# A change to a kernel

A Trainium2 kernel in raw Bass. Each change is traced through the code before it is run; then its result is given, and at the end why.

## The inputs

From the reference program:

~~~python
D_MODEL = 1024
BATCH = 1
SEQ = 512
DEPTH = 1
GRID_W = 64
HEAD_DIM = 64
ATTN_HEADS = 8
ATTN_KV_HEADS = 2
ATTN_GROUP = ATTN_HEADS // ATTN_KV_HEADS
ROPE_THETA = 10000.0
Q_BLOCK = 128
HGRN_HEADS = 8
HGRN_KEY_DIM = 64
HGRN_VAL_DIM = 64
HGRN_CHUNK = 32
ATTN_WIDTH = ATTN_HEADS * HEAD_DIM
KV_WIDTH = ATTN_KV_HEADS * HEAD_DIM
HGRN_KW = HGRN_HEADS * HGRN_KEY_DIM
HGRN_VW = HGRN_HEADS * HGRN_VAL_DIM
D_FF = 2816
NORM_EPS = 1e-6
IN_SPLITS = (ATTN_WIDTH, KV_WIDTH, KV_WIDTH, HGRN_KW, HGRN_KW, HGRN_KW, HGRN_VW, HGRN_VW, D_MODEL, D_MODEL)
IN_WIDTH = 3 * KV_WIDTH + ATTN_WIDTH - KV_WIDTH + 3 * HGRN_KW + 2 * HGRN_VW + 2 * D_MODEL
kernel_name = "hybrid_gqa_axial_hgrn2_macaron"
_drawn_inputs = setup_inputs
def setup_inputs(seed: int = 0) -> dict:
    key = jax.random.key(seed)
    ks = jax.random.split(key, 20)
    f32 = jnp.float32
    def w(k, shape, fan_in):
        return jax.random.normal(k, shape, f32) * (fan_in ** -0.5)
    def gain(k, shape):
        return 1.0 + 0.02 * jax.random.normal(k, shape, f32)
    return {
        "x": jax.random.normal(ks[0], (BATCH, SEQ, D_MODEL), f32),
        "ffn1_norm_g": gain(ks[1], (DEPTH, D_MODEL)),
        "ffn1_w_gate": w(ks[2], (DEPTH, D_MODEL, D_FF), D_MODEL),
        "ffn1_w_up": w(ks[3], (DEPTH, D_MODEL, D_FF), D_MODEL),
        "ffn1_w_down": w(ks[4], (DEPTH, D_FF, D_MODEL), D_FF),
        "mix_norm_g": gain(ks[5], (DEPTH, D_MODEL)),
        "w_in": w(ks[6], (DEPTH, D_MODEL, IN_WIDTH), D_MODEL),
        "q_norm_g": gain(ks[7], (DEPTH, HEAD_DIM)),
        "k_norm_g": gain(ks[8], (DEPTH, HEAD_DIM)),
        "hgrn_lb_logits": 0.1 * jax.random.normal(ks[9], (2, DEPTH + 1, HGRN_KW), f32),
        "hgrn_out_norm_g": gain(ks[10], (DEPTH, HGRN_VW)),
        "w_branch_attn": w(ks[11], (DEPTH, ATTN_WIDTH, D_MODEL), ATTN_WIDTH),
        "w_branch_hgrn": w(ks[12], (DEPTH, HGRN_VW, D_MODEL), HGRN_VW),
        "w_out": w(ks[13], (DEPTH, D_MODEL, D_MODEL), D_MODEL),
        "ffn2_norm_g": gain(ks[14], (DEPTH, D_MODEL)),
        "ffn2_w_gate": w(ks[15], (DEPTH, D_MODEL, D_FF), D_MODEL),
        "ffn2_w_up": w(ks[16], (DEPTH, D_MODEL, D_FF), D_MODEL),
        "ffn2_w_down": w(ks[17], (DEPTH, D_FF, D_MODEL), D_FF),
        "final_norm_g": gain(ks[18], (D_MODEL,)),
    }
def setup_inputs(seed=0):
    import zlib
    import numpy as np
    out = dict(_drawn_inputs(seed))
    spreads = {}
    factors = {'ffn1_norm_g': 5.869,
     'mix_norm_g': 5.759,
     'q_norm_g': 8.0,
     'k_norm_g': 8.0,
     'hgrn_lb_logits': 8.0,
     'hgrn_out_norm_g': 8.0,
     'ffn2_norm_g': 7.548,
     'final_norm_g': 2.91}
    for name, (base, spread) in spreads.items():
        noise = np.random.default_rng([zlib.crc32(name.encode()), seed]).standard_normal(out[name].shape)
        drawn = base * np.exp(spread * noise) if base else spread * noise
        out[name] = __import__('jax').numpy.asarray(drawn.astype(out[name].dtype))
    for name, factor in factors.items():
        out[name] = (out[name] * factor).astype(out[name].dtype)
    return out
~~~

## The kernel

This version passes the check below. Parts that the changes do not touch are left out, as marked.

~~~python
from contextlib import ExitStack
import numpy as np
import concourse.bass as bass
from concourse import mybir
F32 = mybir.dt.float32
F32R = mybir.dt.float32r
I32 = mybir.dt.int32
U32 = mybir.dt.uint32
ALU = mybir.AluOpType
ACT = mybir.ActivationFunctionType
AX = mybir.AxisListType
P = 128
D, S, FF = 1024, 512, 2816
HD = 64
NH, NKV = 8, 2
HH = 8
CHUNK = 32
SUPER = 2 * CHUNK
NSUP = S // SUPER
EPS = 1e-6
ROOT_D = D ** -0.5
KT = D // P
FT = FF // P
ST = S // P
# ... lines 25 to 27 left out
PAIRS = HH // 2
# ... lines 29 to 40 left out
V_TILES = {i: w for w, i in enumerate(i for i, (kind, _) in enumerate(PROJ) if kind in ("av", "hi"))}
# ... lines 42 to 46 left out
TILES = 2 * PAIRS
SCRATCH = 2048
ITEMS = 4 * ST
MIX_CONSTS = [("cos", S), ("sin", S), ("keep", S), ("mask", 2 * SUPER), ("head_mean", P)]
MIX_COLS = sum(w for _, w in MIX_CONSTS)
def build(nc, xT_in, up1, down1, proj, gates, branch, wout, up2, down2, mix_const, small_const, gains, gain_row, lb_logits, x_spill, out):
    with ExitStack() as ctx:
        def sb(name, shape, dt=F32):
            return ctx.enter_context(nc.sbuf_tensor(name, shape, dt))
        def sem(name):
            return ctx.enter_context(nc.semaphore(name))
        small = sb("small", [P, 2 * P])
        ones, ident = small[:, 0:P], small[:, P:2 * P]
# ... lines 60 to 66 left out
        tok_sum = sb("tok_sum", [P, ST, 2])
        tok_b, tok_v, tok_y, tok_t = (sb(n, [P, ST]) for n in ("tok_b", "tok_v", "tok_y", "tok_t"))
# ... lines 69 to 84 left out
        def at(name, kib, shape, dt=F32):
            n = 4 * int(np.prod(shape[1:]))
            assert kib * 1024 + n <= REGION, name
            return nc.alloc_sbuf_tensor_at(name, shape, dt, offset=region_at + int(kib * 1024))
        assert ffn_words * 4 <= 88 * 1024
        g_hi, g_lo = at("g_hi", 0, [P, FT, S], F32R), at("g_lo", 44, [P, FT, S], F32R)
        rs_t = at("rs_t", 94, [P, S])
        gn, sg, un = at("gn", 88, [P, S]), at("sg", 90, [P, S]), at("un", 92, [P, S])
        x_tok = at("x_tok", 94, [P, ST, D])
        out_gain = xT[:, 0:2, :].rearrange("p a b -> p (a b)")
        forget = at("forget", 0, [P, HH, S])
        yb = at("yb", 0, [P, 2 * PAIRS, S], F32R)
        ya_hi, ya_lo = at("ya_hi", 16, [P, 4, S], F32R), at("ya_lo", 24, [P, 4, S], F32R)
        hq, hgate = at("hq", 32, [P, 4, S]), at("hgate", 40, [P, 4, S])
        v_h = at("v_h", 48, [P, ST, S])
        consts = at("consts", 56, [P, MIX_COLS])
        c = {}
        col = 0
        for name, width in MIX_CONSTS:
            c[name] = consts[:, col:col + width]
            col += width
        qk = at("qk", 64, [P, 5, S])
        v_a = at("v_a", 74, [P, ST, P])
        prob = at("prob", 76, [P, 2, S])
        prob_t0 = nc.alloc_sbuf_tensor_at("prob_t0", [P, ST, 4, P], F32, offset=big_at + 2 * 4 * S)
        prob_t1 = [nc.alloc_sbuf_tensor_at("prob_t1a", [P, ST // 2, 4, P], F32, offset=big_at + 6 * 4 * S),
                   at("prob_t1b", 56, [P, ST // 2, 4, P])]
        q_cos = prob
        q_swap = [at("q_swap0", 16, [P, S]), at("q_swap1", 18, [P, S])]
        v_tmp = at("v_tmp", 85, [P, S])
        q_sq, q_ms, q_rs, q_t = (at(n, 87 + 2 * i, [P, S]) for i, n in enumerate(("q_sq", "q_ms", "q_rs", "q_t")))
        silu_tmp = [q_sq, q_ms, q_rs, q_t]
        k_in = [at("k_in0", 64, [P, S]), sq_sum]
        b_cum = [at("b_cum0", 66, [P, S]), at("b_cum1", 68, [P, S])]
        q_pad = [at("q_pad0", 78, [P, 7, S])[:, 0:7:6, :], xT[:, 6:8, :]]
        k_sc = [at("k_sc0", 70, [P, S]), at("k_sc1", 72, [P, S])]
# ... lines 121 to 127 stand in the diff
        decay = [at("decay0", 104, [P, S])[:], at("decay1", 106, [P, S])[:]]
        spare = at("spare", 108, [P, 1, S])
        o_ms, o_rs = at("o_ms", 92, [P, S]), at("o_rs", 94, [P, S])
        o_t = at("o_t", 56, [P, S])
        o_u = at("o_u", 58, [P, S])
        m_hi, m_lo = at("m_hi", 66, [P, KT, S], F32R), at("m_lo", 48, [P, KT, S], F32R)
        places = {"x": xT, "hq": hq, "hgate": hgate, "spare": spare, "k_in0": k_in[0][:].unsqueeze(1),
# ... lines 135 to 141 stand in the diff
        x_loaded = [sem(f"x_loaded{n}") for n in range(KT)]
        const_loaded, small_loaded, mix_loaded = sem("const_loaded"), sem("small_loaded"), sem("mix_loaded")
        hi_done, lo_done, unit_done = sem("hi_done"), sem("lo_done"), sem("unit_done")
        x_done, sq_done, sum_done = sem("x_done"), sem("sq_done"), sem("sum_done")
        hh_done, h_done, mean_done = sem("hh_done"), sem("h_done"), sem("mean_done")
        rv_done, rln_done, ry_done, rs_done = sem("rv_done"), sem("rln_done"), sem("ry_done"), sem("rs_done")
        gate_read, up_read, sig_done = sem("gate_read"), sem("up_read"), sem("sig_done")
        prod_done, act_done, ghi_done, glo_done = sem("prod_done"), sem("act_done"), sem("ghi_done"), sem("glo_done")
        dve_seq, act_seq, pool_seq = sem("dve_seq"), sem("act_seq"), sem("pool_seq")
        lb_loaded, lb_exp, lb_ready = sem("lb_loaded"), sem("lb_exp"), sem("lb_ready")
        proj_read = sem("proj_read")
        vt_done, vn_done = sem("vt_done"), sem("vn_done")
        qsq_done, qms_done, qeps_done, qr_done = sem("qsq_done"), sem("qms_done"), sem("qeps_done"), sem("qr_done")
        cos_done = sem("cos_done")
        qn_done, rope_done = sem("qn_done"), sem("rope_done")
        qswap_done = [sem(f"qswap_done{i}") for i in range(2)]
        s_done, nm_done, p_done, pt_done = sem("s_done"), sem("nm_done"), sem("p_done"), sem("pt_done")
        pta_done, ptb_done, pv_done = sem("pta_done"), sem("ptb_done"), sem("pv_done")
        inv_done, pn_done, yahi_done, yalo_done = sem("inv_done"), sem("pn_done"), sem("yahi_done"), sem("yalo_done")
        fs_done, sl_done, sil_done = sem("fs_done"), sem("sl_done"), sem("sil_done")
        k_done, lf_done, b_done = sem("k_done"), sem("lf_done"), sem("b_done")
        d1_done, edge_done = sem("d1_done"), sem("edge_done")
        fd_done, fac_done, kfar_done, qfar_done = sem("fd_done"), sem("fac_done"), sem("kfar_done"), sem("qfar_done")
        e5_done = sem("e5_done")
# ... lines 166 to 172 stand in the diff
        oeps_done, or_done, on_done, ybhi_done, yblo_done = (sem(n) for n in (
            "oeps_done", "or_done", "on_done", "ybhi_done", "yblo_done"))
        spilled, x_back, sgate_done = sem("spilled"), sem("x_back"), sem("sgate_done")
        br_read, m_done, mhi_done, mlo_done = sem("br_read"), sem("m_done"), sem("mhi_done"), sem("mlo_done")
        xt_done, xtok_done, grow_loaded = sem("xt_done"), sem("xtok_done"), sem("grow_loaded")
        tok_done, res_done, tsq_done, tgain_done = sem("tok_done"), sem("res_done"), sem("tsq_done"), sem("tgain_done")
        tv_done, tln_done, ty_done, trs_done = sem("tv_done"), sem("tln_done"), sem("ty_done"), sem("trs_done")
        out_dve, out_act, out_stored = sem("out_dve"), sem("out_act"), sem("out_stored")
        part_loaded = [[sem(f"part_loaded{i}{h}") for i in range(2)] for h in range(3)]
        first_hi, first_lo, warm_ready = sem("first_hi"), sem("first_lo"), sem("warm_ready")
        FIRST_UNITS, PARTS, PART, WARM, WARM_BANK = 2, 4, UW // 4, 11, 7
        PART_BEHIND = [1, 3, 4]
        RAW_CREDIT, W_CREDIT, BANK_CREDIT = RAW_SLOTS, W_SLOTS, 2
        head_rows = (slice(0, HD), slice(HD, P))
        block = ctx.enter_context(nc.Block())
        last = UNITS - 1
        @block.sync
        def _(sp):
            def x_part(n):
                sp.dma_start(xT[:, n, :], xT_in[:, n, :]).then_inc(x_loaded[n], 16)
            def weight_part(i, h):
                part = slice(PART * h, PART * (h + 1))
                done = raw_loaded[i] if h == PARTS - 1 else part_loaded[h][i]
                sp.dma_start(raw[:, i, part], up1[i, :, part]).then_inc(done, 16)
            sp.dma_start(gain[:], gains).then_inc(const_loaded, 16)
            x_part(0)
            x_part(2)
            weight_part(1, 1)
            x_part(4)
            for h in (2, 3):
# ... lines 203 to 230 left out
            for t in range(ST):
                if t < ST - 1:
# ... lines 233 to 236 left out
            sp.wait_ge(out_stored, 16 * 2 * ST)
        @block.gpsimd
        def _(pool):
# ... lines 240 to 250 left out
            for d in range(2):
                nc.gpsimd.memset(decay[d], 0.0).then_inc(zero_done, 1)
            for masked in sc_m:
                nc.gpsimd.memset(masked[:], 0.0).then_inc(zero_done, 1)
# ... lines 255 to 261 left out
            def spans(u):
# ... lines 263 to 267 left out
                shape = [P, NSUP, 2, 2]
                nc.gpsimd.tensor_tensor(span[:, u % 2, :, :, :].rearrange("p e n m -> p n e m"), ends.unsqueeze(3).to_broadcast(shape),
                                        mids.unsqueeze(2).to_broadcast(shape), ALU.subtract).then_inc(fd_done, 1)
            def query(u):
                pool.wait_ge(e1_done, u + 1)
                pool.wait_ge(sil_done, u // 2 + 1)
                nc.gpsimd.tensor_tensor(q_sc[:], q_sc[:], hq[:, u // 2, :], ALU.mult).then_inc(qs_done, 1)
                pool.wait_ge(qs_done, u + 1)
                pool.wait_ge(fac_done, u + 1)
                late = 1 - u % 2
                nc.gpsimd.tensor_tensor(kq_far[:, :, late, :], supers(q_sc[:])[:, :, CHUNK * late:CHUNK * (late + 1)],
                                        far_q[:, u % 2, :].unsqueeze(2).to_broadcast([P, NSUP, CHUNK]), ALU.mult).then_inc(qfar_done, 1)
            def key_to_end(u):
                pool.wait_ge(ks_done, u + 1)
                pool.wait_ge(fac_done, u + 1)
                if u == 0:
                    pool.wait_ge(pt_done, 2 * ITEMS)
                else:
                    pool.wait_ge(kt_done, u)
                by_chunk = lambda t: t.rearrange("p (m c) -> p m c", c=CHUNK)
                nc.gpsimd.tensor_tensor(by_chunk(k_end[:]), by_chunk(k_sc[u % 2][:]),
                                        growth[:, u % 2, 1 - u % 2, :, :].rearrange("p n m -> p (n m)").unsqueeze(2)
                                        .to_broadcast([P, 2 * NSUP, CHUNK]), ALU.mult).then_inc(ke_done, 1)
            def gate_outputs(t):
                pool.wait_ge(osq_done, t + 1)
                pool.wait_ge(sil_done, HH)
                nc.gpsimd.tensor_tensor(o_t[:], o_t[:], hgate[:, t, :], ALU.mult).then_inc(og_done, 1)
            pool.wait_ge(sil_done, HH)
            pool.wait_ge(pt_done, 2 * ITEMS)
            nc.gpsimd.memset(q_pad[0], 0.0).then_inc(pad_zeroed, 1)
            spans(0)
            query(0)
# ... lines 300 to 307 stand in the diff
            for u in range(TILES - 1):
                query(u + 1)
                key_to_end(u + 1)
                if u and u % 2 == 0:
                    gate_outputs(u // 2 - 1)
                if u + 2 < TILES:
                    spans(u + 2)
            gate_outputs(PAIRS - 1)
            pool.wait_ge(mean_done, 2)
            for n in range(KT):
                accumulate(n == 0, 16 + n)
            pool.wait_ge(grow_loaded, 16)
            for t in range(ST):
                pool.wait_ge(tsq_done, t + 1)
                nc.gpsimd.tensor_tensor(x_tok[:, t, 0:S], x_tok[:, t, 0:S], out_gain[:, 0:S], ALU.mult).then_inc(tgain_done, 1)
        @block.scalar
        def _(act):
            A = nc.scalar.activation
            for i in range(FIRST_UNITS):
                act.dma_start(raw[:, i, 0:PART], up1[i, :, 0:PART]).then_inc(part_loaded[0][i], 16)
            nc.scalar.preload_act_table_set("natural_log_exp_and_others")
            act.dma_start(xT[:, 1, :], xT_in[:, 1, :]).then_inc(x_loaded[1], 16)
            act.dma_start(raw[:, 0, PART:2 * PART], up1[0, :, PART:2 * PART]).then_inc(part_loaded[1][0], 16)
            act.dma_start(xT[:, 3, :], xT_in[:, 3, :]).then_inc(x_loaded[3], 16)
            act.sem_inc(unit_done, W_CREDIT)
            act.sem_inc(hi_done, FIRST_UNITS)
            def split_hi(cst, it=0, width=None):
                if isinstance(it, int):
                    if cst + 4 * it > last:
                        return
                    width = WIDTH[cst + 4 * it]
                act.wait_ge(raw_loaded[cst % 2], 16 * (cst // 2 + 1) + 32 * it)
                act.wait_ge(unit_done, cst + 1 + 4 * it)
                A(w_hi[:, cst % 4, 0:width], raw[:, cst % 2, 0:width], ACT.Copy).then_inc(hi_done, 1)
            def x_tile(r, it, q, split):
# ... lines 343 to 347 left out
                if split:
                    A(h_hi[:, n, :], xT[:, n, :], ACT.Copy,
                      scale=gain[:, bass.ds(8 * r + n, 1)]).then_inc(hh_done, 1)
            def x_to_tokens(groups):
                for g in groups:
                    act.wait_ge(xt_done, g + 1)
                    A(x_tok[:, g // 2, S * (g % 2):S * (g % 2 + 1)], ps[:, XT_BANKS[g % 3], :], ACT.Copy).then_inc(xtok_done, 1)
            def down_tokens():
# ... lines 356 to 359 left out
                for t in range(ST):
# ... lines 361 to 364 left out
                for t in range(ST):
                    act.wait_ge(res_done, ST + t + 1)
# ... lines 367 to 370 left out
                    act.wait_ge(tsq_done, ST + t + 1)
                    A(tok_y[:, t:t + 1], tok_sum[:, t, 1:2], ACT.Ln, bias=tok_b[:, t:t + 1]).then_inc(tln_done, 1)
# ... lines 373 to 376 left out
                    A(x_tok[:, t, 0:S], x_tok[:, t, 0:S], ACT.Copy, scale=tok_y[:, t:t + 1]).then_inc(out_act, 1)
                act.wait_ge(out_act, ST)
                act.dma_start(out[ST - 1, :, 0:S], x_tok[:, ST - 1, 0:S]).then_inc(out_stored, 16)
            def rms_estimate(m):
                act.wait_ge(mean_done, m + 1)
                A(sq[:], ps[:, MEAN_BANK, :], ACT.Copy, scale=1.0 / D, bias=EPS).then_inc(rv_done, 1)
# ... lines 383 to 386 left out
            def ffn(k):
                base, f0 = BASE[f"up{k}"], FT * (k - 1)
                def up_body(it, first=False, groups=()):
                    for q in range(2):
# ... lines 391 to 401 left out
                        A(g_hi[:, 2 * it + q, :], un[:], ACT.Copy).then_inc(ghi_done, 1)
# ... lines 403 to 427 left out
            def first_parts(h):
                part = slice(PART * h, PART * (h + 1))
                for i in range(FIRST_UNITS):
                    act.wait_ge(raw_loaded[i] if h == PARTS - 1 else part_loaded[h][i], 16)
                    A(w_hi[:, i, part], raw[:, i, part], ACT.Copy).then_inc(first_hi, 1)
            first_parts(0)
            act.wait_ge(const_loaded, 16)
            for n in range(KT):
                act.wait_ge(x_loaded[n], 16)
                A(h_hi[:, n, :], xT[:, n, :], ACT.Copy, scale=gain[:, n:n + 1]).then_inc(hh_done, 1)
# ... lines 438 to 446 left out
            def prob_t_copy(q):
# ... lines 448 to 452 left out
                A(prob_t0[:, :, q % 4, :], ps[:, 4, :].rearrange("p (j c) -> p j c", c=P), ACT.Copy).then_inc(pta_done, 1)
            def exp_scores(q):
                for a in range(2):
# ... lines 456 to 458 left out
                    A(prob[:, a, :], ps[:, 2 + a, :], ACT.Exp, bias=neg_max[:, q, a:a + 1],
                      accum_out=prob_sum[:, q, a:a + 1]).then_inc(p_done, 1)
            def normalize_probs(q):
                act.wait_ge(inv_done, q + 1)
                for a in range(2):
                    A(prob[:, a, :], prob[:, a, :], ACT.Copy, scale=inv_sum[:, q, a:a + 1]).then_inc(pn_done, 1)
            def y_hi(t):
                act.wait_ge(pv_done, t + 1)
                A(ya_hi[:, t, :], ps[:, Y_BANKS[t % 2], :], ACT.Copy).then_inc(yahi_done, 1)
# ... lines 468 to 480 left out
            for i, (kind, t) in enumerate(PROJ):
# ... lines 482 to 484 left out
                if 3 <= i <= 7:
# ... lines 486 to 489 left out
                    A(q_ms[:], ps[:, 4, :], ACT.Copy, bias=EPS).then_inc(qeps_done, 1)
# ... lines 491 to 507 left out
                if w is not None:
                    act.wait_ge(vt_done, w + 1)
                    vt = ps[:, 7, :].rearrange("p (a b) -> p a b", b=P)
                    A(v_a[:] if w == 0 else v_h[:, :, P * (w - 1):P * w], vt, ACT.Copy).then_inc(vn_done, 1)
# ... lines 512 to 519 left out
            def log_f(u):
                if u >= 2:
                    act.wait_ge(ks_done, u - 1)
                else:
                    act.wait_ge(s_done, 2 * ITEMS)
                act.wait_ge(fs_done, u + 1)
                A(k_in[u % 2][:], forget[:, u, :], ACT.Identity, bias=one_minus_lb[:, u:u + 1],
                  scale=lb_minus_one[:, u:u + 1]).then_inc(k_done, 1)
                A(forget[:, u, :], forget[:, u, :], ACT.Ln, bias=lb[:, u:u + 1], scale=one_minus_lb[:, u:u + 1]).then_inc(lf_done, 1)
            def exponentials(u):
                act.wait_ge(d1_done, u + 1)
                if u == 0:
                    act.wait_ge(pv_done, PAIRS)
                    act.wait_ge(zero_done, 4)
                if u:
                    act.wait_ge(sc_done, u)
                    act.wait_ge(qe_done, 2 * u)
                b, first, end = b_cum[u % 2], (1, 0)[u % 2], (SUPER - 1, 0)[u % 2]
                A(q_sc[:], k_sc[u % 2][:], ACT.Exp).then_inc(e1_done, 1)
                act.wait_ge(fd_done, u + 1)
                d, b3 = u % 2, b[:].rearrange("p (n c) -> p n c", c=SUPER)
                A(far_q[:, d, :], span[:, d, d, :, 1 - d], ACT.Exp, scale=-1.0)
                A(growth[:, d, :, :, :], span[:, d, :, :, :], ACT.Exp).then_inc(fac_done, 1)
                A(edge[:, d, :, :], b3[:, :, 16:49:32] if d else b3[:, :, 15:48:32], ACT.Exp).then_inc(edge_done, 1)
                act.wait_ge(e1_done, u + 1)
                A(k_sc[u % 2][:], k_sc[u % 2][:], ACT.Exp, scale=-1.0).then_inc(e2_done, 1)
                if u >= 2:
                    act.wait_ge(state_done, u - 1)
                n = slice(first, first + NSUP - 1)
                ends = b[:].rearrange("p (n c) -> p n c", c=SUPER)[:, n, end]
                A(decay[u % 2].rearrange("p (e n) -> p e n", n=NSUP)[:, :, n],
                  ends.unsqueeze(1).to_broadcast([P, HD, NSUP - 1]), ACT.Exp).then_inc(e5_done, 1)
            def norm_mean(t):
                act.wait_ge(oms_done, t + 1)
                A(o_ms[:], ps[:, 6, :], ACT.Copy, bias=EPS).then_inc(oeps_done, 1)
            def norm_exp(t):
                act.wait_ge(oeps_done, t + 1)
                A(o_rs[:], o_ms[:], ACT.Ln).then_inc(act_seq, 1)
                act.wait_ge(act_seq, 5 + t + 1)
                A(o_rs[:], o_rs[:], ACT.Exp, scale=-0.5).then_inc(or_done, 1)
                act.wait_ge(or_done, t + 1)
                if t:
                    act.wait_ge(yblo_done, t)
                A(o_u[:], o_rs[:], ACT.Square).then_inc(oy_done, 1)
            def yb_hi(t):
                act.wait_ge(on_done, t + 1)
                A(yb[:, 2 * t, :], o_u[:], ACT.Copy).then_inc(ybhi_done, 1)
            def keys_to_sbuf(u):
# ... lines 568 to 577 stand in the diff
                    act.wait_ge(on_done, t)
# ... lines 579 to 585 stand in the diff
            g0, g1 = GATES_ATTN
            sigmoids()
            log_f(0)
            split_hi(gate_base + g0 + AHEAD)
            split_hi(gate_base + g1 + AHEAD)
            exponentials(0)
            log_f(1)
            y_hi(3)
            for g in GATES_SILU:
                split_hi(gate_base + g + AHEAD)
# ... lines 596 to 601 stand in the diff
                    split_hi(gate_base + g + AHEAD)
                if u + 2 < TILES:
                    log_f(u + 2)
                if u and u % 2 == 0:
                    norm_exp(u // 2 - 1)
                if u + 1 < TILES:
                    keys_to_sbuf(u + 1)
                for g in GATES_TILE[u][1:]:
                    split_hi(gate_base + g + AHEAD)
                if u % 2:
                    outputs_to_sbuf(u // 2)
                if u + 2 < TILES:
                    exponentials(u + 2)
                if u and u % 2 == 0:
                    yb_hi(u // 2 - 1)
            split_hi(gate_base + GATES_LAST[0] + AHEAD)
            norm_mean(PAIRS - 1)
            norm_exp(PAIRS - 1)
            yb_hi(PAIRS - 1)
            split_hi(gate_base + GATES_LAST[1] + AHEAD)
            base = BASE["branch"]
            for n in range(KT):
                split_hi(base + n + AHEAD)
                for g in (2 * n, 2 * n + 1):
                    if g == 0:
                        act.wait_ge(proj_read, len(PROJ) + 2 * KT + BANK_CREDIT)
                    A(gate_at[g], gate_at[g], ACT.Sigmoid).then_inc(sgate_done, 1)
                act.wait_ge(m_done, n + 1)
                A(m_hi[:, n, :], gate_at[2 * n], ACT.Copy).then_inc(mhi_done, 1)
                if n == 4:
                    act.wait_ge(mlo_done, 4)
# ... lines 633 to 645 left out
        def _(dve):
            V = nc.vector
            seq = [0]
            def link(ins):
                seq[0] += 1
                ins.then_inc(dve_seq, 1)
# ... lines 652 to 686 left out
            def down_tokens():
# ... lines 688 to 690 left out
                dve.wait_ge(xtok_done, 2 * ST)
                dve.wait_ge(unit_done, base + half_units + W_CREDIT)
                for t in range(ST):
# ... lines 694 to 697 left out
                dve.wait_ge(tsq_done, ST)
                V.tensor_scalar(tok_b[:], tok_sum[:, :, 0], EPS, None, ALU.add).then_inc(tv_done, 1)
# ... lines 700 to 703 left out
                for t in range(ST):
# ... lines 705 to 709 left out
                    dve.wait_ge(tsq_done, ST + t + 1)
# ... lines 711 to 714 left out
                finish(ST - 1)
# ... lines 716 to 798 left out
            def lower_bound():
# ... lines 800 to 803 left out
                V.tensor_scalar(gq8[:], gain[:, 32:33], HD ** -0.5, None, ALU.mult)
# ... lines 805 to 818 left out
            for i, (kind, t) in enumerate(PROJ):
# ... lines 820 to 863 left out
            def cumulate(u):
# ... lines 865 to 870 left out
                tt(chunks(k_sc[u % 2][:]), b3, mid.unsqueeze(2).to_broadcast([P, 2 * NSUP, CHUNK]), ALU.subtract).then_inc(d1_done, 1)
            def normalize(t):
                dve.wait_ge(oy_done, t + 1)
                link(stt(o_u[:], o_u[:], -0.5, o_ms[:], ALU.mult, ALU.mult))
# ... lines 875 to 878 left out
            def yb_lo(t):
                dve.wait_ge(ybhi_done, t + 1)
                tt(yb[:, 2 * t + 1, :], o_u[:], yb[:, 2 * t, :].bitcast(F32), ALU.subtract).then_inc(yblo_done, 1)
                dve.wait_ge(yblo_done, t + 1)
            def query_key(u):
                par = u % 2
                dve.wait_ge(e2_done, u + 1)
                dve.wait_ge(k_done, u + 1)
                tt(k_sc[par][:], k_sc[par][:], k_in[par][:], ALU.mult).then_inc(ks_done, 1)
                dve.wait_ge(ks_done, u + 1)
                dve.wait_ge(fac_done, u + 1)
                tt(kq_far[:, :, par, :], supers(k_sc[par][:])[:, :, CHUNK * par:CHUNK * (par + 1)],
                   growth[:, par, par, :, par].unsqueeze(2).to_broadcast([P, NSUP, CHUNK]), ALU.mult).then_inc(kfar_done, 1)
            def query_from_edge(u):
                dve.wait_ge(edge_done, u + 1)
                dve.wait_ge(qs_done, u + 1)
                if u < 2:
                    dve.wait_ge(pad_zeroed, u + 1)
                if u >= 2:
                    dve.wait_ge(o_done, u - 1)
                for a, rows in enumerate(head_rows):
                    tt(chunks(q_pad[u % 2][rows, a, :]), chunks(q_sc[rows, :]),
                       edge[rows, u % 2, :, :].rearrange("p n m -> p (n m)").unsqueeze(2).to_broadcast([HD, 2 * NSUP, CHUNK]),
                       ALU.mult).then_inc(qe_done, 1)
            def mask_scores(u):
                dve.wait_ge(sc_done, u + 1)
                if u >= 2:
                    dve.wait_ge(o_done, u - 1)
                d = u % 2
                V.copy_predicated(sc_m[d][:], c["mask"][:, SUPER * d:SUPER * (d + 1)].bitcast(U32).unsqueeze(1).unsqueeze(1)
# ... lines 909 to 920 stand in the diff
            gate_evac(g0)
            for j in range(HH):
                silu(j)
            cumulate(0)
            gate_lo(g0)
            gate_evac(g1)
            gate_lo(g1)
            g2, g3, g4 = GATES_SILU
            gate_evac(g2)
            y_lo(3)
            query_key(0)
            query_from_edge(0)
            gate_lo(g2)
            gate_evac(g3)
            cumulate(1)
            gate_lo(g3)
            gate_lo(g4)
            gate_evac(g4)
            dve.wait_ge(zero_done, 4)
            for u in range(TILES):
                t, odd = u // 2, u % 2
                if odd and u + 1 < TILES:
                    query_key(u + 1)
                mask_scores(u)
                if not odd:
                    query_key(u + 1)
                scan_states(u)
                gate_lo(GATES_TILE[u][0])
                if odd and t:
                    yb_lo(t - 1)
                if u + 1 < TILES:
                    query_from_edge(u + 1)
                if u + 2 < TILES:
# ... lines 954 to 990 left out
        def _(pe):
            T = nc.tensor
            def product(bank, slot, tiles, moving_hi, moving_lo, first_wait=None, start=True, stop=True, off=0):
                for j in range(tiles):
# ... lines 995 to 997 left out
                    T.matmul(ps[:, bank, :], w_hi[:, slot, cols], moving_hi(j), start=start and j == 0, stop=False)
                    T.matmul(ps[:, bank, :], w_hi[:, slot, cols], moving_lo(j), start=False, stop=False)
                    ins = T.matmul(ps[:, bank, :], w_lo[:, slot, cols], moving_hi(j), start=False,
                                   stop=stop and j == tiles - 1)
                return ins
# ... lines 1003 to 1006 left out
            def mean(m):
# ... lines 1008 to 1010 left out
                T.matmul(ps[:, MEAN_BANK, :], ones, sq_sum[:], start=True, stop=True).then_inc(mean_done, 1)
            def x_transposes(g):
# ... lines 1013 to 1015 left out
                for i in range(4):
                    ins = T.transpose(ps[:, XT_BANKS[g % 3], P * i:P * (i + 1)], xT[:, 4 * half + i, P * t:P * (t + 1)], ident)
                ins.then_inc(xt_done, 1)
            def token_products(t, half, slot, kp, last=False):
                rows = slice(P * t, P * (t + 1))
                for i in range(2):
# ... lines 1022 to 1024 left out
                    T.matmul(ps[:, bank, :], g_hi[:, j, rows], w_hi[:, slot, cols], start=first, stop=False)
                    T.matmul(ps[:, bank, :], g_lo[:, j, rows], w_hi[:, slot, cols], start=False, stop=False)
                    ins = T.matmul(ps[:, bank, :], g_hi[:, j, rows], w_lo[:, slot, cols], start=False, stop=end)
                return ins
            def down_tokens():
                base, half_units = BASE["down2"], FT // 2
                pe.wait_ge(xtok_done, 2 * ST)
                for half in range(2):
# ... lines 1033 to 1035 left out
                    for kp in range(half_units - (2 if half else 0)):
# ... lines 1037 to 1040 left out
                        for t in range(ST):
                            ins = token_products(t, half, cst % 4, kp)
                        ins.then_inc(unit_done, 1)
                cst = base + FT - 2
                pe.wait_ge(lo_done, cst + 2 + RAW_CREDIT)
                for t in range(ST):
                    token_products(t, 1, cst % 4, half_units - 2)
                    token_products(t, 1, (cst + 1) % 4, half_units - 1).then_inc(tok_done, 1)
            def first_pair():
                banks = UP_BANKS
                for j in range(KT):
# ... lines 1052 to 1054 left out
                    for i, bank in enumerate(banks):
                        if new:
                            pe.wait_ge(first_hi, FIRST_UNITS * h + i + 1)
                        T.matmul(ps[:, bank, :], w_hi[:, i, cols], h_hi[:, j, :], start=j == 0, stop=False)
                    pe.wait_ge(h_done, j + 1)
                    for i, bank in enumerate(banks):
                        T.matmul(ps[:, bank, :], w_hi[:, i, cols], h_lo[:, j, :], start=False, stop=False)
                    for i, bank in enumerate(banks):
                        if new:
                            pe.wait_ge(first_lo, FIRST_UNITS * h + i + 1)
                        ins = T.matmul(ps[:, bank, :], w_lo[:, i, cols], h_hi[:, j, :], start=False, stop=j == KT - 1)
                        if j == KT - 1:
                            ins.then_inc(unit_done, 1)
# ... lines 1068 to 1106 left out
            for _ in range(WARM):
                T.matmul(ps[:, WARM_BANK, :], g_lo[:, 0, 0:P], g_lo[:, 0, :], start=True, stop=True)
            ffn(1)
            base = BASE["proj"]
            def scores(q):
# ... lines 1112 to 1114 left out
                for a in range(2):
                    if q:
                        pe.wait_ge(p_done, 2 * q - 1 + a)
                    rows = slice(HD * a, HD * (a + 1))
                    T.matmul(ps[:, 2 + a, :], qk[rows, 1 + t, P * qt:P * (qt + 1)], qk[rows, 0, :],
                             start=True, stop=True).then_inc(s_done, 1)
            def prob_transposes(q):
                for a in range(2):
# ... lines 1123 to 1127 left out
                    for j in range(ST):
                        ins = T.transpose(ps[:, 4 + a, P * j:P * (j + 1)], prob[:, a, P * j:P * (j + 1)], ident)
                    ins.then_inc(pt_done, 1)
            def weighted(t):
# ... lines 1132 to 1139 left out
                for j in range(ST):
                    for a, rows in enumerate(head_rows):
                        probs = prob_t1[j // 2][:, j % 2, :, :] if a else prob_t0[:, j, :, :]
                        ins = T.matmul(ps[rows, Y_BANKS[t % 2], :], v_a[:, j, rows], probs.rearrange("p s c -> p (s c)"),
                                       start=j == 0, stop=j == ST - 1)
                ins.then_inc(pv_done, 1)
# ... lines 1146 to 1152 left out
            for i, (kind, t) in enumerate(PROJ):
# ... lines 1154 to 1162 left out
                if w is not None:
                    pe.wait_ge(proj_read, i + BANK_CREDIT)
                    if w:
                        pe.wait_ge(vn_done, w)
                    for j in range(ST):
                        ins = T.transpose(ps[:, 7, P * j:P * (j + 1)], v_tmp[:, P * j:P * (j + 1)], ident)
                    ins.then_inc(vt_done, 1)
                if 2 <= i <= 6:
                    m = i - 2
                    pe.wait_ge(qsq_done, m + 1)
                    if m:
                        pe.wait_ge(qeps_done, m)
                    T.matmul(ps[:, 4, :], c["head_mean"], q_sq[:], start=True, stop=True).then_inc(qms_done, 1)
                items(i - FIRST_ITEM)
            def gate_unit(g):
                cst = BASE["gates"] + g
                pe.wait_ge(lo_done, cst + 1 + RAW_CREDIT)
                pe.wait_ge(proj_read, len(PROJ) + g + 1)
                h_unit(g % 2, cst).then_inc(unit_done, 1)
            def gate_first_half(g):
                cst = BASE["gates"] + g
                pe.wait_ge(lo_done, cst + 1 + RAW_CREDIT)
                pe.wait_ge(proj_read, len(PROJ) + g + 1)
                product(g % 2, cst % 4, KT // 2, lambda j: h_hi[:, j, :], lambda j: h_lo[:, j, :], stop=False)
            def gate_second_half(g):
                cst = BASE["gates"] + g
                product(g % 2, cst % 4, KT // 2, lambda j: h_hi[:, KT // 2 + j, :], lambda j: h_lo[:, KT // 2 + j, :],
                        start=False, off=KT // 2).then_inc(unit_done, 1)
            for q, g in zip(range(len(PROJ) - FIRST_ITEM, ITEMS + 3), GATES_ATTN):
                gate_unit(g)
                items(q)
            for g in GATES_SILU:
# ... lines 1195 to 1210 stand in the diff
                pe.wait_ge(ks_done, u + 1)
                if u:
                    pe.wait_ge(scm_done, u)
                for n in range(NSUP):
                    cols, out = slice(SUPER * n, SUPER * (n + 1)), slice(SUPER * (n // 2), SUPER * (n // 2 + 1))
                    for a, rows in enumerate(head_rows):
                        T.matmul(ps[head_rows[n % 2], 2 + a, out], k_sc[u % 2][rows, cols], q_sc[rows, cols], start=True, stop=True)
                pe.wait_ge(kfar_done, u + 1)
                pe.wait_ge(qfar_done, u + 1)
                early, late = u % 2, 1 - u % 2
                for n in range(NSUP):
                    s0 = SUPER * (n % 2) + CHUNK * early
                    cols = slice(SUPER * (n // 2) + CHUNK * late, SUPER * (n // 2) + CHUNK * (late + 1))
                    for a, rows in enumerate(head_rows):
                        ins = T.matmul(ps[s0:s0 + CHUNK, 2 + a, cols], kq_far[rows, n, early, :], kq_far[rows, n, late, :],
# ... lines 1226 to 1242 stand in the diff
                pe.wait_ge(scm_done, u + 1)
                pe.wait_ge(qe_done, 2 * u + 2)
                pe.wait_ge(state_done, u + 1)
                if d == 0 and t:
                    pe.wait_ge(ocp_done, 4 * t)
                for a in range(2):
                    h = 2 * t + a
                    for n in range(NSUP):
                        j, tokens = n // 2, head_rows[n % 2]
                        at_col = P * a + SUPER * (j // 2)
                        T.matmul(ps[head_rows[j % 2], OUT_BANKS[n % 2], at_col:at_col + SUPER], v_h[tokens, j, HD * h:HD * (h + 1)],
                                 sc_m[d][tokens, a, j, :], start=d == 0 and a == 0 and n < 4, stop=False)
                for n in (0, 2, 1, 3, 4, 6, 5, 7):
                    if n == (NSUP - 1 if d else 0):
                        continue
                    j = n // 2
                    out = ps[head_rows[j % 2], OUT_BANKS[n % 2], 0:2 * P].rearrange("p (a q c) -> p a q c", a=2, c=SUPER)[:, :, j // 2, :]
                    ins = T.matmul(out, state[d][:, :, n + 1 if d else n - 1], q_pad[d][:, :, SUPER * n:SUPER * (n + 1)],
                                   start=False, stop=d == 1 and n >= 3)
                ins.then_inc(o_done, 1)
            key_transposes(0)
            chunk_scores(0)
            for u in range(TILES):
                contributions(u)
                gate_first_half(GATES_TILE[u][0])
                if u and u % 2 == 0:
                    mean_square(u // 2 - 1)
                gate_second_half(GATES_TILE[u][0])
                if u + 1 < TILES:
                    key_transposes(u + 1)
# ... lines 1273 to 1302 left out
def kernel(**inputs):
# ... lines 1304 to 1321 left out
    at, start = {}, 0
    for name, width in (("aq", NH * HD), ("ak", P), ("av", P), ("hq", S), ("ff", S), ("fb", S), ("hi", S), ("hg", S),
                        ("ga", D), ("gb", D)):
        at[name] = start
        start += width
    head = np.arange(HD)
    def cols(kind, t):
        if kind == "aq":
            return at["aq"] + np.concatenate([HD * t + head, HD * (t + 4) + head])
        if kind == "hf":
            return at[("ff", "fb")[t % 2]] + block(t // 2)
        return at[kind] + block(t)
    w_in = a["w_in"][0]
    proj = square_units(w_in, [cols(kind, t) for kind, t in PROJ])
    pair_rows = np.concatenate([np.concatenate([HD * t + head, HD * (t + 4) + head]) for t in range(4)])
# ... lines 1337 to 1341 left out
    def column_tiles(v):
        return v.reshape(-1, P).T
# ... lines 1344 to 1347 left out
    lb = a["hgrn_lb_logits"].reshape(2, 2, PAIRS, 2, HD).transpose(3, 4, 1, 2, 0).reshape(P, 2, HH)
    grid_w, n_freq = 64, HD // 4
# ... lines 1350 to 1353 left out
    cos = np.cos(ang).astype(np.float32)[:, p % 32].T
    sin = np.sin(ang).astype(np.float32)[:, p % 32].T * np.where(p % HD < 32, -1.0, 1.0)[:, None]
# ... lines 1356 to 1358 left out
    head_mean = (p[:, None] // HD == p[None] // HD) / HD
    consts = np.concatenate([cos, sin, keep, mask, head_mean], axis=1).astype(np.float32)
# ... lines 1361 to 1369 left out
    out = nc.dram_tensor("out_dram", (ST, P, D), F32, kind="ExternalOutput").ap()
# ... lines 1371 to 1374 left out
~~~

## The check

Each version is built for the chip and then run in the instruction-level simulator with its race detector on. The run must end, and the outputs must be finite and agree with the reference within bounds. A version can fail by a data race, a semaphore race, a deadlock, NaN or inf, wrong values, a read of memory that it has not written, or a refusal by the build. The simulator fills memory that was never written with NaN and refuses most reads of bytes that still belong to an earlier tile.

## Change 1, to the kernel above

~~~diff
--- before.py
+++ after.py
@@ -121,7 +121,7 @@
         q_sc, k_end = at("q_sc", 74, [P, S]), at("k_end", 76, [P, S])
         span, growth = at("span", 63, [P, 2, 2, NSUP, 2]), at("growth", 63.25, [P, 2, 2, NSUP, 2])
         edge, far_q = at("edge", 63.5, [P, 2, NSUP, 2]), at("far_q", 63.625, [P, 2, NSUP])
-        k_nat = [at("k_nat0", 80, [P, ST, P]), at("k_nat1", 88, [P, ST, P])]
+        k_nat, con_sb = at("k_nat", 80, [P, ST, P]), at("con_sb", 88, [P, HD * NSUP])
         kq_far = at("kq_far", 82, [P, NSUP, 2, CHUNK])
         state = [at("state0", 84, [P, HD, NSUP]), at("state1", 86, [P, HD, NSUP])]
         sc_m = [at("sc_m0", 96, [P, 2, ST, SUPER]), at("sc_m1", 98, [P, 2, ST, SUPER])]
@@ -135,7 +135,7 @@
                   "k_in1": k_in[1][:].unsqueeze(1)}
         gate_at = [places[name][:, n, :] for name, n in GATE_PLACES]
         ps = ctx.enter_context(nc.psum_tensor("ps", [P, 8, S], F32))
-        OUT_BANKS = (5, 7)
+        OUT_BANKS = (4, 5)
         UP_BANKS, RES_BANKS, MEAN_BANK, Y_BANKS = (0, 2), 4, 6, (6, 7)
         XT_BANKS, TOK_BANKS = (4, 5, 7), (4, 0)
         raw_loaded = [sem(f"raw_loaded{i}") for i in range(RAW_SLOTS)]
@@ -166,7 +166,7 @@
         e1_done, e2_done = sem("e1_done"), sem("e2_done")
         qs_done, ks_done, ke_done, qe_done = sem("qs_done"), sem("ks_done"), sem("ke_done"), sem("qe_done")
         sc_done, scm_done, kt_done, kn_done = sem("sc_done"), sem("scm_done"), sem("kt_done"), sem("kn_done")
-        zero_done, con_done, state_done = sem("zero_done"), sem("con_done"), sem("state_done")
+        zero_done, con_done, ccp_done, state_done = sem("zero_done"), sem("con_done"), sem("ccp_done"), sem("state_done")
         o_done, osq_done, oms_done = sem("o_done"), sem("osq_done"), sem("oms_done")
         ocp_done, pad_zeroed = sem("ocp_done"), sem("pad_zeroed")
         oy_done, og_done = sem("oy_done"), sem("og_done")
@@ -300,8 +300,6 @@
             key_to_end(0)
             pool.wait_ge(sil_done, HH)
             pool.wait_ge(pv_done, PAIRS)
-            for masked in k_nat:
-                nc.gpsimd.memset(masked[:], 0.0).then_inc(zero_done, 1)
             pool.wait_ge(spilled, 16)
             nc.gpsimd.memset(q_pad[1], 0.0).then_inc(pad_zeroed, 1)
             spans(1)
@@ -568,10 +566,13 @@
                 act.wait_ge(kt_done, u + 1)
                 if u:
                     act.wait_ge(con_done, u)
-                else:
-                    act.wait_ge(zero_done, 6)
-                for b, tokens in enumerate(head_rows):
-                    A(k_nat[b][tokens, :, :].rearrange("p j c -> p (j c)"), ps[tokens, 6, :], ACT.Copy).then_inc(kn_done, 1)
+                A(k_nat[:].rearrange("p j c -> p (j c)"), ps[:, 7, :], ACT.Copy).then_inc(kn_done, 1)
+            def contributions_to_sbuf(u):
+                act.wait_ge(con_done, u + 1)
+                if u:
+                    act.wait_ge(state_done, u)
+                A(con_sb[:].rearrange("p (e j b) -> p b j e", j=ST, b=2),
+                  ps[:, 6:8, 0:S // 2].rearrange("p b (j e) -> p b j e", e=HD), ACT.Copy).then_inc(ccp_done, 1)
             def outputs_to_sbuf(t):
                 act.wait_ge(o_done, 2 * t + 2)
                 if t:
@@ -579,7 +580,7 @@
                 for a, rows in enumerate(head_rows):
                     out = o_t[rows, :].rearrange("p (q j b c) -> p q j b c", q=2, j=2, c=SUPER)
                     for j, from_rows in enumerate(head_rows):
-                        A(out[:, :, j, :, :], ps[from_rows, OUT_BANKS[0]:OUT_BANKS[1] + 1:2, P * a:P * (a + 1)]
+                        A(out[:, :, j, :, :], ps[from_rows, OUT_BANKS[0]:OUT_BANKS[1] + 1, P * a:P * (a + 1)]
                           .rearrange("p b (q c) -> p q b c", c=SUPER), ACT.Copy).then_inc(ocp_done, 1)
                 act.wait_ge(ocp_done, 4 * t + 4)
                 A(o_ms[:], o_t[:], ACT.Square).then_inc(osq_done, 1)
@@ -596,6 +597,7 @@
             keys_to_sbuf(0)
             exponentials(1)
             for u in range(TILES):
+                contributions_to_sbuf(u)
                 if u and u % 2 == 0:
                     norm_mean(u // 2 - 1)
                 for g in GATES_TILE[u][:1]:
@@ -909,12 +911,12 @@
                                   .to_broadcast([P, 2, ST, SUPER]),
                                   ps[:, 2:4, 0:S // 2].rearrange("p a (j b) -> p a j b", b=SUPER)).then_inc(scm_done, 1)
             def scan_states(u):
-                dve.wait_ge(con_done, u + 1)
+                dve.wait_ge(ccp_done, u + 1)
                 dve.wait_ge(e5_done, u + 1)
                 if u >= 2:
                     dve.wait_ge(o_done, u - 1)
                 turn = slice(None, None, -1 if u % 2 else 1)
-                con, flat = ps[:, 4, :], state[u % 2][:].rearrange("p e n -> p (e n)")
+                con, flat = con_sb[:], state[u % 2][:].rearrange("p e n -> p (e n)")
                 V.tensor_tensor_scan(flat[:, turn], decay[u % 2][:, turn], con[:, turn], 0.0, ALU.mult, ALU.add).then_inc(state_done, 1)
             g0, g1 = GATES_ATTN
             dve.wait_ge(s_done, 2 * ITEMS)
@@ -1195,16 +1197,14 @@
                 gate_unit(g)
             def mean_square(t):
                 pe.wait_ge(osq_done, t + 1)
-                pe.wait_ge(kn_done, 2 * min(2 * t + 3, TILES))
+                pe.wait_ge(ccp_done, min(2 * t + 3, TILES))
                 T.matmul(ps[:, 6, :], c["head_mean"], o_ms[:], start=True, stop=True).then_inc(oms_done, 1)
             def key_transposes(u):
                 pe.wait_ge(ke_done, u + 1)
-                if u >= 3 and u % 2:
-                    pe.wait_ge(oeps_done, u // 2)
                 if u:
-                    pe.wait_ge(kn_done, 2 * u)
+                    pe.wait_ge(ccp_done, u)
                 for j in range(ST):
-                    ins = T.transpose(ps[:, 6, P * j:P * (j + 1)], k_end[:, P * j:P * (j + 1)], ident)
+                    ins = T.transpose(ps[:, 7, P * j:P * (j + 1)], k_end[:, P * j:P * (j + 1)], ident)
                 ins.then_inc(kt_done, 1)
             def chunk_scores(u):
                 pe.wait_ge(qs_done, u + 1)
@@ -1226,17 +1226,17 @@
                                        start=True, stop=True)
                 ins.then_inc(sc_done, 1)
             def contributions(u):
-                pe.wait_ge(kn_done, 2 * u + 2)
+                pe.wait_ge(kn_done, u + 1)
                 if u == 0:
                     pe.wait_ge(vn_done, 5)
-                if u:
-                    pe.wait_ge(state_done, u)
+                if u >= 3:
+                    pe.wait_ge(oeps_done, (u - 1) // 2)
                 for n in range(NSUP):
-                    j = n // 2
+                    j, tokens = n // 2, head_rows[n % 2]
                     for a, rows in enumerate(head_rows):
                         h = u // 2 * 2 + a
-                        ins = T.matmul(ps[rows, 4, :].rearrange("p (e n) -> p e n", n=NSUP)[:, :, n],
-                                       k_nat[n % 2][:, j, HD * a:HD * (a + 1)], v_h[:, j, HD * h:HD * (h + 1)], start=True, stop=True)
+                        ins = T.matmul(ps[rows, 6 + n % 2, HD * j:HD * (j + 1)],
+                                       k_nat[tokens, j, HD * a:HD * (a + 1)], v_h[tokens, j, HD * h:HD * (h + 1)], start=True, stop=True)
                 ins.then_inc(con_done, 1)
             def outputs(u):
                 t, d = u // 2, u % 2
~~~

### Trace

1. The hunks, in order.
- H1: `k_nat` becomes one [P, ST, P] tensor at 80 KiB; new `con_sb` [P, 512] at 88 KiB, where `k_nat1` stood.
- H2: `OUT_BANKS` (5, 7) becomes (4, 5).
- H3: new semaphore `ccp_done`.
- H4: GpSimd memsets of `k_nat` removed; `zero_done` ends at 4.
- H5: `keys_to_sbuf` is one copy from bank 7, `kn_done` +1 per tile, `zero_done >= 6` wait removed; new `contributions_to_sbuf` copies banks 6:8 to `con_sb`.
- H6: `outputs_to_sbuf` reads banks 4:6.
- H7: ScalarE loop starts with `contributions_to_sbuf(u)`.
- H8: `scan_states` waits on `ccp_done`, reads `con_sb`.
- H9: `mean_square` and `key_transposes` wait on `ccp_done`; transposes go to bank 7; an `oeps_done` wait removed.
- H10: `contributions` contracts over 64 tokens, writes banks 6 and 7, waits on `kn_done >= u + 1` and `oeps_done`.

2. Shapes and values. NSUP = 8, ST = 4, TILES = 8. Matmul n: j = n // 2, bank 6 + n % 2, columns 64j to 64j + 63, partitions of head a. Super-chunk n is tokens 64n onward, which is block j, partitions `head_rows[n % 2]`; the slice `k_nat[tokens, j, ...]` selects what the zero padding selected before. Columns 0:256 of both banks are fully written on 128 partitions. The copy puts (b, j, e) at e·8 + j·2 + b = e·8 + n, the `(e n)` order of `state`. Both sides are [P, 2, 4, 64], three free dims. The layout agrees.

3. Row tiles. `tokens` starts at partition 0 for even n and 64 for odd n. The Trainium skill, "PSUM — Partial Sum Buffer", states that different row tiles may not write one bank at the same time. Even n goes to bank 6, odd n to bank 7; within a bank only the column tile differs. Each matmul is `start=True, stop=True`, so cleared bits harm nothing. No collision inside `contributions`.

4. Can a full-row matmul meet a row-tile write in bank 6 or 7? `key_transposes(u + 1)` waits `ccp_done >= u + 1`, which follows `con_done >= u + 1`. `contributions(u)` waits `kn_done >= u + 1`, which follows `kt_done >= u + 1`. `mean_square` is taken in step 6. Bank 7 alternates transposes(u), key copy(u), contributions(u), contribution copy(u), each pair linked by a semaphore.

5. `k_nat` and `con_sb`. The key copy writes all of `k_nat`, so no zeroing is needed; reuse waits `con_done >= u`. `con_sb` is written whole before `scan_states(u)` (`ccp_done >= u + 1`), and rewritten after `state_done >= u`. The removed `zero_done >= 6` wait carried `sil_done >= HH` and `pv_done >= PAIRS`. 80–82 KiB lies past `prob` (76–80) and between the slices of `q_pad0` (78–80, 90–92). 88–90 KiB overlaps `q_sq` (87–89) and `q_ms` (89–91), the `silu_tmp` tensors. Chain: GpSimd `pool.wait_ge(sil_done, HH)`, then `key_to_end(0)`, `ke_done`, `kt_done`, `kn_done`, `con_done`, the copy. The silu reads are ordered before the first `con_sb` write. The remaining `zero_done >= 4` waits match the four remaining increments.

6. Bank 6 and the mean. TensorE trip u: `contributions(u)`, then for u = 2, 4, 6 `mean_square(u // 2 - 1)`. For t = 0 it waits `ccp_done >= 3`, the copy of tile 2; t = 1 gives 5 (u = 4), t = 2 gives 7 (u = 6), t = 3 gives min(9, 8) = 8. ScalarE runs `contributions_to_sbuf(2)` then `norm_mean(0)`, so the order is consistent. The next writer of bank 6 is `contributions(3)`, waiting `oeps_done >= 1`; u = 4 gives 1, u = 5 gives 2 (mean 1 in trip 4), u = 7 gives 3. For u = 4 no mean lies between 3 and 4; `kn_done >= 5` comes from ScalarE, and `key_transposes(4)` earlier waited `ccp_done >= 4`, so the copy of tile 3 had finished reading bank 6. The removed `oeps_done` wait in `key_transposes` guarded bank 6 only.

7. First use of banks 6 and 7. `Y_BANKS = (6, 7)`: `weighted(3)` writes bank 7, read by ScalarE `y_hi(3)` and VectorE `y_lo(3)`; `weighted(2)` uses bank 6. Before the change transposes(0) went to bank 6 and bank 7 was first written by `outputs(0)`. Now `key_transposes(0)` writes bank 7 after only `ke_done >= 1`. What precedes `ke_done`? `key_to_end(0)` waits `ks_done >= 1`, from VectorE `query_key(0)`. The VectorE order is `y_lo(3)`, `query_key(0)`. The analogous `yb_lo` shows the hi/lo pattern; the body of `y_lo` is left out, but the low part needs `ya_hi[:, 3]`, hence `yahi_done >= 4`, which puts ScalarE's read of bank 7 before `y_lo(3)` starts.

8. Is VectorE's own read in `y_lo(3)` complete when `ks_done` rises? `ks_done` is incremented on completion of a later VectorE instruction. The same skill page states the VectorE queue is strict FIFO; it does not state completion order in words. Whether `y_lo` ends with a wait on `yalo_done`, as `yb_lo` does on `yblo_done`, is in lines left out. The placement of `y_lo(3)` before `query_key(0)` matters. TensorE write against `weighted(3)`: `exponentials(0)` waits `pv_done >= PAIRS`, then `e2_done`, `ks_done`. This remains a possible race, not a shown one.

9. Output banks 4 and 5. Bank 4 formerly took contributions from tile 0, now it is first written by `outputs(0)`, later. Its earlier readers (`prob_t_copy`, `q_ms`) precede `pv_done >= PAIRS`, since `weighted` consumes the copies. `outputs` pairs `tokens = head_rows[n % 2]` with `OUT_BANKS[n % 2]`, so row tiles stay apart; `start` on n < 4 covers both banks and both partition halves. The slice 4:6 has two banks, as 5:8:2 had. Reuse waits `ocp_done >= 4 * t`. `mean_square(3)` waits `osq_done >= 4` (after `ocp_done >= 16`) and `ccp_done >= 8`, which covers all readers of 4, 5, 6, 7 at that point.

10. Deadlock. Trip u on TensorE: contributions(u) needs key copy(u), issued on ScalarE in trip u − 1 after transposes(u), which need `ccp_done >= u`, the first item of ScalarE trip u − 1. `contributions_to_sbuf(u)` needs `state_done >= u`; `scan_states(u − 1)` needs `ccp_done >= u`, `e5_done >= u` (issued in trip u − 3 or before the loop) and `o_done >= u − 2`. Before `scan_states(u)` for even u VectorE runs `query_key(u + 1)`, needing `exponentials(u + 1)`, issued before ScalarE trip u. `exponentials(1)` waits `sc_done >= 1` from `chunk_scores(0)`, ahead of contributions(0). `exponentials(u + 2)` waits `sc_done >= u + 2` from TensorE trip u, which needs `scm_done >= u + 1` only. No cycle appears. Each of `ccp_done`, `kn_done` has one incrementing engine; both reach 8.

11. Weighing. Values, space, legality and counts close. The riskiest new access is `key_transposes(0)` into bank 7 against the `y_lo(3)` read; it is covered by `pool.wait_ge(ks_done, u + 1)`, with `y_lo(3)` issued just before `query_key(0)`. No printed line shows a certain fault. The forecast is a pass, with a race on bank 7 as the likeliest alternative.

Verdict before the run: it passes the check (chance of passing: 77 in 100).

### Result

The version passed the check. It also gave the right result on a Trainium2 chip.

## Why change 1 passed

A near version failed with a data race:

~~~text
PsumBankConflict: PSUM bank conflict (core 0): DVE READ(ps) and the earlier PE WRITE(ps) both use PSUM bank 2, partitions 0-31, and nothing orders them: the earlier instruction is PE instruction #2603 and engine DVE is only synchronized with PE instructions through #2594.
Prior Instruction I-5190 :  PE Matmult out=[dt.float32@ps_set+1408:[[4096, 64], [1, 64]]] in=[dt.float32@v_h_62_set+1024:[[2048, 64], [1, 64]], dt.float32@k_nat_89_set+256:[[512, 64], [1, 64]]] start_tensor_calc=True stop_tensor_calc=True tile_size=(64, 64) tile_position=(0, 0) 
[cut]
~~~

From that version to this one (the hunks that bear on the fault; 5 others are left out):

~~~diff
--- before.py
+++ after.py
@@ -573,5 +573,5 @@
                     act.wait_ge(state_done, u)
                 A(con_sb[:].rearrange("p (e j b) -> p b j e", j=ST, b=2),
-                  ps[:, 2:4, S // 2:S].rearrange("p b (j e) -> p b j e", e=HD), ACT.Copy).then_inc(ccp_done, 1)
+                  ps[:, 6:8, 0:S // 2].rearrange("p b (j e) -> p b j e", e=HD), ACT.Copy).then_inc(ccp_done, 1)
             def outputs_to_sbuf(t):
                 act.wait_ge(o_done, 2 * t + 2)
@@ -1229,11 +1230,11 @@
                 if u == 0:
                     pe.wait_ge(vn_done, 5)
-                if u:
-                    pe.wait_ge(ccp_done, u)
+                if u >= 3:
+                    pe.wait_ge(oeps_done, (u - 1) // 2)
                 for n in range(NSUP):
                     j, tokens = n // 2, head_rows[n % 2]
                     for a, rows in enumerate(head_rows):
                         h = u // 2 * 2 + a
-                        ins = T.matmul(ps[rows, 2 + n % 2, S // 2 + HD * j:S // 2 + HD * (j + 1)],
+                        ins = T.matmul(ps[rows, 6 + n % 2, HD * j:HD * (j + 1)],
                                        k_nat[tokens, j, HD * a:HD * (a + 1)], v_h[tokens, j, HD * h:HD * (h + 1)], start=True, stop=True)
                 ins.then_inc(con_done, 1)
~~~

The rule is in the Trainium skill, "PSUM — Partial Sum Buffer": two engines on one bank and quadrant collide even on disjoint columns, so guards go by bank. The message applies the same rule.

The weak place was finding two banks for `contributions`, one per row tile. The near version used columns `S // 2` onward of banks 2 and 3. The message's matmul is that one: offset 1408 = 2·512 + 256 + 64·2 is bank 2, j = 2, and its inputs are `v_h` and `k_nat`. The VectorE read is likely `mask_scores`, which reads `ps[:, 2:4, 0:S // 2]` after `sc_done >= u + 1`. That wait covers `chunk_scores(0)`, but `contributions(0)` follows it on TensorE with no wait on `scm_done`, so nothing orders the two.

This version keeps that read and writes `ps[rows, 6 + n % 2, ...]`, leaving banks 2 and 3 to the scores. The new sharers of banks 6 and 7 are ordered:
- `pe.wait_ge(kn_done, u + 1)` puts the key copy out of bank 7 first.
- `pe.wait_ge(ccp_done, u)` holds the next transposes until the copy to `con_sb` ends.
- `pe.wait_ge(ccp_done, min(2 * t + 3, TILES))` does the same for the mean in bank 6.
- `pe.wait_ge(oeps_done, (u - 1) // 2)` protects the read in `norm_mean`.

The trace in hindsight. Steps 4 and 6 decided it: they linked each user of banks 6 and 7 inside the tile loop by a semaphore, and their counts hold.

Step 10 is false in "needs `scm_done >= u + 1` only": `chunk_scores(u + 1)` also waits on `qs_done`, `ks_done`, `kfar_done` and `qfar_done` at u + 2. Its place in TensorE trip u is in left-out lines.

Step 7 guessed the `yahi_done >= 4` wait from the unprinted `y_lo`. Step 9 rested on the unprinted waits of `weighted` and the unprinted call of `mean_square(3)`.

Step 8's doubt about bank 7 is settled for the check: no race was reported. Step 11 called that access covered by `pool.wait_ge(ks_done, u + 1)`, with `y_lo(3)` issued just before `query_key(0)`. The chip run gave right values, which does not show which line orders that pair.

To carry over. When matmul outputs move to other PSUM banks, list every ScalarE and VectorE access to those banks, including accesses to other columns, and find a semaphore that orders each against the new writes, both before them and after them.
